# A change to a kernel

A Trainium2 kernel in raw Bass. Each change is traced through the code before it is run; then its result is given, and at the end why.

## The inputs

From the reference program:

~~~python
D_MODEL = 1024
BATCH = 1
SEQ = 256
DEPTH = 2
DEC_BATCH = 8
DEC_SEQ = 4
PAST_LEN = 1024
PAGE_SIZE = 128
N_EVEN = (DEPTH + 1) // 2
N_ODD = DEPTH // 2
H_A = 8
D_A = 64
Q_BLOCK = 128
MIX_A = H_A * D_A
H_B = 4
DK_B = 128
DV_B = 128
CONV_W = 4
DELTA_CHUNK = 64
CONV_DIM = H_B * (2 * DK_B + DV_B)
MIX_B = H_B * DV_B
MIX_EVEN = MIX_A + MIX_B
EVEN_WIDTHS = (MIX_A, MIX_A, MIX_A, H_A, CONV_DIM, H_B, H_B, MIX_B)
EVEN_PROJ = MIX_A * 3 + H_A + CONV_DIM + 2 * H_B + MIX_B
D_C = 2 * D_MODEL
H_C = 8
GD_C = D_C // H_C
CHUNK_C = 128
N_GROUPS = 4
EXPERTS_PER_GROUP = 8
N_EXPERTS = N_GROUPS * EXPERTS_PER_GROUP
TOP_K_INNER = 2
D_EXPERT = 256
EPS = 1e-6
kernel_name = 'fox_deltanet_gmlp_hmoe_step'
~~~

The reference program's inputs, by name, type and shape:

~~~text
x_prompt: float32 [1, 256, 1024]
x_sample: float32 [8, 4, 1024]
cache_k: float32 [1, 80, 128, 8, 64]
cache_v: float32 [1, 80, 128, 8, 64]
cache_logf: float32 [1, 80, 128, 8]
state_delta: float32 [1, 8, 4, 128, 128]
state_conv: float32 [1, 8, 3, 1536]
page_table: int32 [8, 8]
norm_mix: float32 [2, 1024]
norm_ffn: float32 [2, 1024]
norm_final: float32 [1024]
w_in_even: float32 [1, 1024, 3600]
w_out_even: float32 [1, 1024, 1024]
fox_forget_bias: float32 [1, 8]
dn_conv_w: float32 [1, 4, 1536]
dn_a_log: float32 [1, 4]
dn_dt_bias: float32 [1, 4]
dn_norm_w: float32 [1, 128]
w_in_odd: float32 [1, 1024, 4096]
gm_ln_w: float32 [1, 2048]
gm_ln_b: float32 [1, 2048]
gm_spatial_w: float32 [1, 8, 128, 128]
gm_spatial_b: float32 [1, 8, 128]
w_out_odd: float32 [1, 2048, 1024]
moe_router_group: float32 [2, 1024, 4]
moe_router_expert: float32 [2, 1024, 32]
moe_w_gate: float32 [2, 32, 1024, 256]
moe_w_up: float32 [2, 32, 1024, 256]
moe_w_down: float32 [2, 32, 256, 1024]
~~~

## The kernel

This version passes the check below. Parts that the changes do not touch are left out, as marked.

~~~python
from contextlib import ExitStack
import concourse.bass as bass
from concourse import mybir
F32 = mybir.dt.float32
I32 = mybir.dt.int32
ALU = mybir.AluOpType
ACT = mybir.ActivationFunctionType
AX = mybir.AxisListType
P = 128
D = 1024
KD = D // P
TP, NB, QS = 256, 8, 4
TS = NB * QS
T = TP + TS
# ... lines 15 to 19 left out
HB, DB = 4, 128
# ... lines 21 to 26 left out
NE = NG * EG
# ... lines 28 to 40 left out
MSLOTS, RSLOTS = 3 * QE, 20
# ... lines 42 to 49 left out
SEMS = """x_loaded small_loaded rest_loaded pagetab_loaded ss_done rms_done h_ready hT_ps hT_dve hT_act
# ... lines 51 to 57 left out
 dl_o_ps dl_o dl_osq dl_oss_ps dl_mixed dl_vexp dl_su_ps dl_su dl_st_out
  x_new ws_loaded ws_ps ws_done   gm_v_ps gm_v gm_u_ps gm_u gm_sum gm_sq
 gm_m_ps gm_m up_home rr_rows gm_o_ps rl_ps rl_sb rt_e4x rank_ps flag_ready meta_rdy
 p_rdy p_chain pw_rdy spb_ps spb_ev g_ps xgd xga gu_ps silu act t_ps at_ev dn_ps y_ev o_ps xadd
 hot_ps hot_act side_dve wd_half wd_last part_loaded part_ps
 rr_done  out_misc s0_stored dve_chain act_chain pool_chain """.split()
class Named(dict):
    __getattr__ = dict.__getitem__
def build(nc, t):
    ctx = ExitStack()
    with ctx:
# ... lines 69 to 71 left out
        s_w = [ctx.enter_context(nc.semaphore(f"w_slot{i}")) for i in range(RSLOTS)]
        s_k = [ctx.enter_context(nc.semaphore(f"k_slot{i}")) for i in range(4)]
        s_v = [ctx.enter_context(nc.semaphore(f"v_quad{i}")) for i in range(2)]
        ps = ctx.enter_context(nc.psum_tensor("ps", [P, 8, 512], F32))
# ... lines 76 to 78 left out
        arena = sb("arena", [P, RSLOTS * UNIT + 1441])
        ring = arena[:, 0:RSLOTS * UNIT].rearrange("p (s n) -> p s n", s=RSLOTS)
# ... lines 81 to 146 left out
        A = 10692
# ... lines 148 to 168 left out
        mixT = hT
        S0 = wk(0, NB * HB, P)
# ... lines 171 to 178 left out
        vexp = wk(A, NB, P)
# ... lines 180 to 190 left out
        k4, dq4 = wk(5632, P), wk(5760, TS)
# ... lines 192 to 208 left out
        M = (RSLOTS - SLOTS) * UNIT
# ... lines 210 to 222 left out
        homes = [(cst[:, 512:1536], 4), (work[:, M + 384:M + 1408], 4), (lfp[:, :, :, :].rearrange("p a b c -> p (a b c)"), 2),
# ... lines 224 to 228 left out
        for tile_, n_pieces in homes:
            for piece in range(n_pieces):
                HOMES.append((len(HOMES) // KD, len(HOMES) % KD, tile_[:, DE * piece:DE * (piece + 1)], tile_, piece, n_pieces))
# ... lines 232 to 283 left out
        def cview(u):
            return ring[:, u % SLOTS, :].rearrange("p (c d) -> p c d", c=2)
# ... lines 286 to 291 left out
        in_slot = [[w for p, w in enumerate(SEQ) if p % RSLOTS == sl and p not in (QE, QE + 1)] for sl in range(RSLOTS)]
        def place(what):
            sl = SEQ.index(what) % RSLOTS
# ... lines 295 to 315 left out
        def wait_moe(eng, layer, r, u):
            if isinstance(r, int) and u in AT_HOME:
                eng.wait_ge(s.up_home, 16 * len(homes) * (layer + 1))
            elif isinstance(r, int):
                wait_first(eng, layer, ("unit", u))
                if RSLOTS <= u < RSLOTS + QE:
# ... lines 322 to 391 left out
        def _(sp):
            for i, (r0, n) in enumerate(TOK):
# ... lines 394 to 409 left out
            def even_used(u):
# ... lines 411 to 414 left out
                else:
                    sp.wait_ge(s.gm_o_ps, 5)
            def odd_used(j):
                if j < 8:
                    sp.wait_ge(s.gm_v_ps, v_no("s0" if j < 4 else "s1"))
                elif j < 16:
                    sp.wait_ge(s.gm_u_ps, 2 * (j - 8) + 2)
                elif j < 23:
                    sp.wait_ge(s.w_used, 3 + j - 15)
                else:
                    sp.wait_ge(s.gm_o_ps, 10)
            def place_of(u, r=0):
                q, j = u // MSLOTS, u % MSLOTS
                if j >= 2 * QE:
                    return QE * q + j - 2 * QE
                return QE * q + [w for w in range(QE) if u in (gate_no(r, q, w), up_no(r, q, w))][0]
            def moe_load(layer, r, u, which=None):
                j = u % MSLOTS
                e = place_of(u, r)
                gates = [gate_no(r, u // MSLOTS, w) for w in range(QE)]
                m = WD if j >= 2 * QE else WG if u in gates else WU
                w = m[layer, e:e + 1] if which is None else m[layer, bass.ds(which, 1)]
                load(moe_slot(r, u), w.rearrange("e (p k) f -> p (e k f)", p=P))
            def down_cols(layer, u, which, part):
                sl, cs = moe_slot(0, u), DOWN_COLS[part]
                sp.dma_start(ring[:, sl, :].rearrange("p (c d) -> p c d", c=FT)[:, :, cs],
                             WD[layer, bass.ds(which, 1)].rearrange("e (p c) d -> p (e c) d", p=P)[:, :, cs])\
                    .then_inc((s_w[sl], s.wd_half, s.wd_last)[part], 16)
            def up_half(layer, u, which, hf):
                sl, cs = moe_slot(0, u), slice(UNIT // 2 * hf, UNIT // 2 * (hf + 1))
                sp.dma_start(ring[:, sl, cs], WU[layer, bass.ds(which, 1)].rearrange("e (p k) f -> p (e k f)", p=P)[:, cs])\
                    .then_inc(s.part_loaded if hf else s_w[sl], 16)
            def first_free(layer, u):
                old = u - RSLOTS
                q, j = old // MSLOTS, old % MSLOTS
                if old in [gate_no(0, 0, w) for w in range(QE)]:
                    sp.wait_ge(s.part_ps, 6 * layer + 4)
                elif j < 2 * QE:
                    sp.wait_ge(s.gu_ps, past(layer, 0, NQ, q + 1))
                else:
                    sp.wait_ge(s.dn_ps, past(layer, 0, NQ, q + 1))
                if place_of(old) == X_EXPERT:
                    sp.wait_ge(s.hot_ps, 4 * layer + (2 if j < 2 * QE else 3))
            def round_free(layer, r, u):
                q, j = u // MSLOTS, u % MSLOTS
                if j == 0:
# ... lines 461 to 470 stand in the diff
                        c0 = KD * e + k0 - at
                        sp.dma_start(tile_[:, DE * c0:DE * (c0 + k1 - k0)],
                                     WU[layer, e:e + 1].rearrange("e (p k) f -> p (e k f)", p=P)[:, DE * k0:DE * k1])\
                            .then_inc(s.up_home, 16)
            def fill_even():
                def over_weights(*us):
                    for u in us:
                        even_used(EVEN_UNITS - SLOTS + (u - EVEN_UNITS) % SLOTS)
                        moe_load(0, 0, in_slot[u][0][1])
                over_weights(2, 3, 4, 5)
                sp.wait_ge(s.dl_oss_ps, 1)
# ... lines 482 to 500 stand in the diff
                        odd_used(ODD_UNITS - SLOTS + u)
                        moe_load(1, 0, in_slot[u][0][1])
                sp.wait_ge(s.gm_sum, 6)
                for u in (14, 15):
                    moe_load(1, 0, u)
                over_weights(0)
                sp.wait_ge(s.gm_m, mix_no(NU - 1) + 1)
                for u in (11, 12, 13, 16):
                    moe_load(1, 0, u)
                sp.wait_ge(s.out_misc, 16 * 13)
                for u in (8, 9, 10):
                    moe_load(1, 0, u)
                over_weights(1, 2, 3)
                moe_load(1, 0, 17)
                over_weights(4, 5, 6, 7)
# ... lines 516 to 522 stand in the diff
                m = WD if j >= 2 * QE else WG if u in gates else WU
                sl, cs = moe_slot(0, u), slice(UNIT // 4 * qr, UNIT // 4 * (qr + 1))
                sp.dma_start(ring[:, sl, cs], m[layer, e:e + 1].rearrange("e (p k) f -> p (e k f)", p=P)[:, cs])\
                    .then_inc(s_w[sl] if qr == 3 else s.part_loaded, 16)
            def first_loads(layer):
                for qr in range(3):
                    sp.wait_ge(s.part_ps, 6 * layer + 1 + qr)
                    for u in range(RSLOTS, RSLOTS + QE):
                        refill_quarter(layer, u, qr)
                for u in range(RSLOTS, RSLOTS + QE):
                    first_free(layer, u)
                    refill_quarter(layer, u, 3)
                for u in range(RSLOTS + QE + len(AT_HOME), MOE_UNITS):
                    if u == MSLOTS * X_TURN + len(AT_HOME):
                        sp.wait_ge(s.flag_ready, layer + 1)
                    which = None
                    if u >= MSLOTS * X_TURN:
                        which = sp.value_load(perm[0:1, place_of(u):place_of(u) + 1], min_val=0, max_val=NE - 1)
                    first_free(layer, u)
                    if u < MOE_UNITS - 2 * QE:
                        moe_load(layer, 0, u, which)
                    elif u < MOE_UNITS - QE:
                        up_half(layer, u, which, 0)
                    else:
                        if u == MOE_UNITS - QE:
                            for v in range(MOE_UNITS - 2 * QE, MOE_UNITS - QE):
                                up_half(layer, v, sp.value_load(perm[0:1, place_of(v):place_of(v) + 1], min_val=0,
                                                                max_val=NE - 1), 1)
                        down_cols(layer, u, which, 0)
                for part in (1, 2):
                    for u in range(MOE_UNITS - QE, MOE_UNITS):
                        down_cols(layer, u, sp.value_load(perm[0:1, place_of(u):place_of(u) + 1], min_val=0, max_val=NE - 1),
                                  part)
            def odd_load(j):
                load(oslot(j), odd_src[j])
            def odd_first(r):
                sp.wait_ge(s.gu_ps, past(0, r, NQ, NQ))
                for j in range(SLOTS):
                    odd_load(j)
            def final_weights(r):
                sp.wait_ge(s.gu_ps, past(1, r, NQ, NQ))
                sp.dma_start(nfw, t["norm_final"].rearrange("(o d) -> o d", o=1).partition_broadcast(P))\
                    .then_inc(s.ws_loaded, 16)
# ... lines 566 to 608 left out
            sp.dma_start(S0[:, :, :], t["state_delta"][0].rearrange("b h k v -> k (b h) v")).then_inc(s.s0_loaded, 16)
            for layer in range(2):
# ... lines 611 to 615 left out
                with sp.If(more(sp, layer) > 0):
                    with sp.Fori(1, ROUNDS) as r:
                        for u in range(MOE_UNITS):
                            round_free(layer, r, u)
                            moe_load(layer, r, u)
# ... lines 621 to 646 left out
            for j, i in enumerate(ROWS_FIRST):
# ... lines 648 to 650 left out
                sp.dma_start(dst, htok[0:m, i, :]).then_inc(s.out_misc, 16)
            sp.wait_ge(s.out_misc, 16 * 16)
# ... lines 653 to 744 left out
            pool.wait_ge(s.vpage_free, 32)
            pool.wait_ge(s_k[2], 64 * 4)
            v_load(1, 1)
            pool.wait_ge(s.dl_t_ps, inv_no(6, 1))
            nc.gpsimd.memset(wqf, 0.0).then_inc(s.pool_chain, 1)
        @block.tensor
        def _(pe):
            mm = nc.tensor.matmul
            tr = nc.tensor.transpose
            def hT_copied(n, k):
                pe.wait_ge((s.hT_dve, s.hT_act)[k % 2], 4 * n + k // 2 + 1)
            def transpose_k(n, k, tiles=ROWS_FIRST):
                if k >= 4:
                    hT_copied(n, k - 4)
                for i in tiles:
                    last = tr(ps[:, x_bank(k), P * i:P * (i + 1)], x[:, i, k::KD], ident[:, :])
                if 1 in tiles:
                    last.then_inc(s.hT_ps, 1)
            def transpose_tile(src, j, late=()):
                for k in range(KD):
                    for jj in range(j + 1) if j == 2 and k in late else (j,):
                        if j < 2 and k in late:
                            continue
                        i = ROWS_FIRST[jj]
                        last = tr(ps[:, k, P * i:P * (i + 1)], src[:, i, k::KD], ident[:, :])
                    if j == 2:
                        last.then_inc(s.hT_ps, 1)
            def spin(bank, n):
                for _ in range(n):
                    mm(ps[:, bank, 0:2 * P], ident[:, :], cum[:, 0:2 * P], start=True, stop=True)
            def out_proj(j, c):
                if c == 0:
                    wait_even(pe, 14 + j)
                w = cview(14 + j)
                for i in range(2):
                    for hf in range(2):
                        mm(ps[:, 2 * i + hf, :], mixT[:, 2 * j + c, P * i:P * (i + 1)],
                           w[:, c, 512 * hf:512 * (hf + 1)],
                           start=(j == 0 and c == 0), stop=False)
                if c == 1:
                    for e in range(2):
                        for qr in range(4):
                            last = mm(ps[TS * qr:TS * (qr + 1), 4, 0:QC], mixT[:, 2 * j + e, TP:T],
# ... lines 788 to 799 stand in the diff
                                  w[:, e, 512 * (b % 2):512 * (b % 2 + 1)], start=False, stop=e == 1)
                    last.then_inc(stop_sem, 1)
            pe.wait_ge(s.pool_chain, ident_made)
            for _ in range(20):
                mm(ps[:, 0, 0:P], ident[:, :], ident[:, :], start=True, stop=True)
            for j in range(3):
                pe.wait_ge(s.h_ready, j + 1)
                transpose_tile(htok, j)
            def small():
                pe.wait_ge(s.pool_chain, consts_made)
                pe.wait_ge(s.small_loaded, 16 * SMALL)
                pe.wait_ge(s.fz_copied, 2)
                for k in range(KD):
                    g = k % QE
                    last = mm(ps[EC * g:EC * (g + 1), 4, 0:T], wsm[:, k, :], hT[:, k, :], start=k < QE, stop=k >= QE)
                last.then_inc(s.first_ps, 1)
                tr(ps[:, 6, 0:48], cwr[0:48, :], ident[0:48, 0:48]).then_inc(s.first_ps, 1)
                for c in range(NCT):
                    last = tr(ps[:, 5, 24 * c:24 * (c + 1)], scin[0:24, P * c:P * (c + 1)], ident[0:24, 0:24])
                last.then_inc(s.first_ps, 1)
            def small_sums():
                pe.wait_ge(s.fz_copied, 4)
                for i, (r0, m) in enumerate(TOK):
                    last = mm(ps[0:m, 7, 16 * i:16 * i + 16], fzT[:, r0:r0 + m], fold[:, :], start=True, stop=True)
                last.then_inc(s.first_ps, 1)
            def norm_sums(bank, src, heads, done):
                for j in range(heads):
                    g, e = j % QE, j // QE
                    last = mm(ps[EC * g:EC * (g + 1), bank, 0:T], osel[:, 1 - e:EC + 1 - e], src[:, j, :],
                              start=e == 0, stop=j + QE >= heads)
                last.then_inc(done, 1)
            def norm_row(j):
                return bc(ident[:, EC * (j % QE) + j // QE:EC * (j % QE) + j // QE + 1], [P, P])
            def to_rows(src, i, bank):
                r0, m = TOK[i]
                for c in range(4):
                    last = tr(ps[0:m, bank, P * c:P * (c + 1)], src[:, c, r0:r0 + m], ident[:, :])
                last.then_inc(s.kv_ps, 1)
            for c in range(28):
                if c % 2 == 0:
                    wait_even(pe, c // 2)
                if c >= 4:
                    pe.wait_ge(s.proj_done, c - 3)
# ... lines 843 to 894 left out
            def pa_scores(h):
# ... lines 896 to 904 left out
                for qb, c0, nk in ((0, 0, P), (1, P, TP)):
                    last = mm(b[:, c0:c0 + nk], qkT[o:o + 64, pr, P * qb:P * (qb + 1)], qkT[o:o + 64, 4 + pr, 0:nk],
# ... lines 907 to 1140 left out
            for i, (r0, m) in enumerate(TOK):
# ... lines 1142 to 1148 left out
                    last = mm(ps[:, bank, P * h:P * (h + 1)], kdt[:, i, h, :], wv[:, i, h, :], start=True, stop=True)
                last.then_inc(s.dl_s_ps, 1)
            def from_states():
                for w in range(2):
                    for b in range(NB):
                        for h in range(HB):
                            last = mm(ps[TS * h:TS * (h + 1), 5 - w, 0:P], wqz[:, 2 * h + w, TS * b:TS * (b + 1)],
                                      S0[:, HB * b + h, :], start=b == 0, stop=b == NB - 1)
                return last
            pe.wait_ge(s.dl_w, 6)
            state_step(0, 2)
            pe.wait_ge(s.dl_qdec, 1)
            pe.wait_ge(s.s0_loaded, 16)
            from_states().then_inc(s.dl_s_ps, 1)
            pe.wait_ge(s.dl_s, 1)
            for h in range(HB):
                last = mm(ps[:, 3, P * h:P * (h + 1)], wkT[:, 1, h, :], Sp[:, 0, h, :], start=True, stop=True)
            last.then_inc(s.dl_s_ps, 1)
            pe.wait_ge(s.dl_s, 3)
            state_step(1, 2)
            def o_prompt(h):
                b = ps[:, 6 + h % 2, :]
                if h >= 2:
                    pe.wait_ge(s.dl_o, h - 1)
                for i in range(2):
                    mm(b[:, P * i:P * (i + 1)], wv[:, i, h, :], dQK[:, i, h, :], start=(i == 0), stop=False,
                       skip_group_check=True)
                mm(b[:, P:TP], Sp[:, 0, h, :], cv[:, h, P:TP], start=False, stop=False, skip_group_check=True)
            def o_sample(h):
                o, hs = ps[:, 6 + h % 2, TP:T], slice(TS * h, TS * (h + 1))
                mm(o, q4[hs, :], ident[hs, hs], start=False, stop=False, skip_group_check=True)
                mm(o, v4[hs, :], dq4[hs, :], start=False, stop=True, skip_group_check=True).then_inc(s.dl_o_ps, 1)
            o_prompt(0)
            o_prompt(1)
            pe.wait_ge(s.dl_w, 7)
            o_sample(0)
            o_sample(1)
            for h in (2, 3):
                o_prompt(h)
                o_sample(h)
            def broadcast(h):
                mm(ps[:, (5, 6, 7, 5)[h], 0:T], norm_row(h), osr[:, :], start=True,
# ... lines 1191 to 1200 stand in the diff
            pe.wait_ge(s.dl_osq, 1)
            norm_sums(6, osq, HB, s.dl_oss_ps)
            out_proj(0, 1)
            out_proj(1, 0)
            pe.wait_ge(s.dl_rms, 4)
            for h in range(3):
                broadcast(h)
# ... lines 1208 to 1225 stand in the diff
                    transpose_k(n, k, ROWS_FIRST[0:2])
                pe.wait_ge(s.x_new, 3 * n)
                pe.wait_ge(s.pool_chain, consts_made + layer + 1)
                for j in range(0, KD + 2, 2):
                    for k in (j, j + 1):
                        if k < KD:
                            transpose_k(n, k, ROWS_FIRST[2:] if k < EARLY else ROWS_FIRST)
                    for k in (j - 2, j - 1):
                        if k >= 0:
                            hT_copied(n, k)
                            last = mm(ps[0:36, 4, 0:T], wr[:, layer, k, :], hT[:, k, :], start=k == 0, stop=k == KD - 1)
                last.then_inc(s.rl_ps, 1)
                pe.wait_ge(s.rl_sb, 3 * layer + 2)
                for i in range(3):
                    last = tr(ps[:, 5, 36 * i:36 * i + 36], lgT[0:36, P * i:P * (i + 1)], ident[0:36, 0:36])
                last.then_inc(s.rl_ps, 1)
                rk = ps[:, 4, 0:3 * NE].rearrange("p (t e) -> p t e", t=3)
                mm(rk, one[0:1, :], bc(esr[0:1, :].rearrange("p (o e) -> p o e", o=1), [1, 3, NE]), start=True, stop=False,
                   skip_group_check=True)
                spin(0, 14)
                pe.wait_ge(s.rt_e4x, 2 * layer + 1)
                mm(rk[:, 0:2, :], ut, ohs[:, 0:2, :], start=False, stop=False, skip_group_check=True)
                mm(rk[:, 2, :], ut[0:TS, :], ohs[0:TS, 2, :], start=False, stop=False, skip_group_check=True)
                mm(rk[:, 1:3, :], one, bc(ohs[:, 0:1, :], [P, 2, NE]), start=False, stop=False, skip_group_check=True)
                mm(rk[:, 2, :], one, ohs[:, 1, :], start=False, stop=True, skip_group_check=True).then_inc(s.rank_ps, 1)
                for j in range(3):
                    n_ = TOK[j][1]
                    last = mm(ps[:, 1, 0:NE], one[0:n_, :], ohs[0:n_, j, :], start=j == 0, stop=j == 2)
                last.then_inc(s.rank_ps, 1)
                spin(0, 4)
                def round_(r, part, ask=None):
                    def W(sm_, per, n):
                        pe.wait_ge(sm_, past(layer, r, per, n))
                    first = isinstance(r, int)
                    def gather(q, ks):
                        for k in ks:
                            if k == 0:
                                W(s.p_rdy, NQ, q + 1)
                                if q == NQ - 1:
                                    rows_taken(q - 1)
                                elif q >= 2:
                                    W(s.xadd, 5 * NQ, 5 * (q - 1))
# ... lines 1268 to 1314 left out
                    def spread():
                        pe.wait_ge(s.meta_rdy, 2 * layer + 2)
                        rows_taken(1)
                        for a, src in enumerate((sp1, sp2, w1, w2)):
# ... lines 1319 to 1398 left out
                    def hot_in():
                        pe.wait_ge(s.side_dve, 4 * layer + 1)
                        rows_taken(X_TURN)
                        for i, (r0, m) in enumerate(TOK):
# ... lines 1403 to 1537 left out
            for ev in V_ORDER:
# ... lines 1539 to 1550 left out
                if ev == V_ORDER[1]:
                    pe.wait_ge(s.rr_rows, 1)
                    for i, (r0, m) in enumerate(TOK):
# ... lines 1554 to 1629 left out
            out_last(uT, oview(23), NU - 2, s.gm_o_ps)
            moe(1, 3)
        @block.scalar
        def _(act):
# ... lines 1634 to 1661 left out
            def norm_stats(n_):
                for j, i in enumerate(ROWS_FIRST):
                    act.wait_ge(s.x_new, 3 * (n_ - 1) + j + 1)
# ... lines 1665 to 1674 left out
            for j, i in enumerate(ROWS_FIRST):
# ... lines 1676 to 1723 left out
            def store_rows(i):
                r0, m = TOK[i]
                for nm, src in (("k", ktok), ("v", vtok)):
# ... lines 1727 to 1730 left out
                    act.dma_start(dst, src[0:m, i, :]).then_inc(s.out_misc, 16)
                dst = t["logf_prompt"][0, 0, r0:r0 + m] if i < 2 else t["logf_sample"][0].rearrange("b l h -> (b l) h")
                act.dma_start(dst, lf[0:m, i, :]).then_inc(s.out_misc, 16)
# ... lines 1734 to 1736 left out
            for h in range(HA):
# ... lines 1738 to 1740 left out
                for qb, c0, nk in ((0, 0, P), (1, P, TP)):
                    j = 2 * h + qb
                    act.wait_ge(s.pa_max, 2 * h + 2)
                    A_(pP[:, h % 2, c0:c0 + nk], b[:, c0:c0 + nk], ACT.Exp, bias=pmax[:, j:j + 1],
# ... lines 1745 to 1759 left out
            act.dma_start(t["conv_sample"][0].rearrange("b w c -> (b w) c"), cst[0:24, :]).then_inc(s.out_misc, 16)
            act.dma_start(t["conv_prompt"][0, 0], cst[24:27, :]).then_inc(s.out_misc, 16)
            def k_tile(m):
                act.wait_ge(s.kt_ps, m + 1)
                if m == 4:
                    act.wait_ge(s.out_misc, 16 * 11)
# ... lines 1766 to 1796 left out
                act.wait_ge(s.dl_tok_ps, j + 1)
                A_((ktok if j % 2 == 0 else vtok)[0:m, i, :], ps[0:m, row_bank_of(j), :], ACT.Copy).then_inc(s.dl_tok, 1)
            rows_copied(3)
            act.wait_ge(s.sa_o_ps, 4)
            for e in range(2):
                dst = mixT[64 * e:64 * e + 64, 0:NPAIR, TP + 16:TP + 32].rearrange("p c (b q) -> p c b q", b=4)
                for c in range(NPAIR):
                    src = ps[64 * e:64 * e + 64, 5, P * c:P * (c + 1)].rearrange("p (b j) -> p b j", b=4)
                    last = A_(dst[:, c], src[:, :, 8 * c + 4 * e:8 * c + 4 * e + 4], ACT.Copy)
                last.then_inc(s.sa_o, 1)
            rows_copied(4)
            rows_copied(5)
            act.wait_ge(s.dl_tok, 6)
            act.wait_ge(s.dl_scaled, 1)
            for i in range(3):
                m = TOK[i][1]
                for h in range(HB):
                    A_(kbe[0:m, i, h, :], kdt[0:m, i, h, :], ACT.Copy, scale=bex[0:m, i, h:h + 1])
                    A_(vb[0:m, i, h, :], vb[0:m, i, h, :], ACT.Copy, scale=beta[0:m, i, h:h + 1])
            act.wait_ge(s.dl_cols, 2)
            for i in range(3):
                m = TOK[i][1]
                for h in range(HB):
                    last = A_(kdt[:, i, h, :] if i < 2 else k4[TS * h:TS * (h + 1), :], kdt[0:m, i, h, :], ACT.Copy,
                              scale=kdc[0:m, i, h:h + 1])
            last.then_inc(s.dl_scaled, 1)
            for i in range(3):
                act.wait_ge(s.dl_w_ps, i + 1)
                src = ps[:, 2 * i + 1, :].rearrange("p (h c) -> p h c", h=HB)
                if i < 2:
                    A_(wkT[:, i], src, ACT.Copy).then_inc(s.dl_w, 1)
                else:
                    act.wait_ge(s.pool_chain, consts_made + 3)
                    A_(wqd[:, :, 0, :, 0:QS], src[:, :, 0:TS].rearrange("p h (b q) -> p h b q", q=QS), ACT.Copy).then_inc(s.dl_w, 1)
            act.wait_ge(s.dl_s_ps, 2)
            A_(q4, ps[:, 4, 0:P], ACT.Copy).then_inc(s.dl_w, 1)
            for h in range(HB):
                act.wait_ge(s.dl_o_ps, h + 1)
                A_(oT[:, h, :], ps[:, 6 + h % 2, 0:T], ACT.Copy).then_inc(s.dl_o, 1)
            act.wait_ge(s.dl_o, HB)
            A_(osq[:, :, :], oT[:, :, :], ACT.Square).then_inc(s.dl_osq, 1)
            act.wait_ge(s.dl_oss_ps, 1)
# ... lines 1839 to 1846 stand in the diff
                A_(lgT[0:36, 0:T], ps[0:36, 4, 0:T], ACT.Copy).then_inc(s.rl_sb, 1)
                for i in (2, 0, 1):
                    scale_rows(n_, i)
                act.wait_ge(s.rt_e4x, 2 * layer + 2)
                A_(e5, d5, ACT.Exp).then_inc(s.rl_sb, 1)
                def round_(r, part, ask=None):
                    first = isinstance(r, int)
                    def W(sm_, per, n):
                        act.wait_ge(sm_, past(layer, r, per, n))
                    def rows_in(q):
                        if first and q == 1:
                            act.wait_ge(s.meta_rdy, 2 * layer + 2)
                        for k in range(1, KD, 2):
                            W(s.g_ps, KD * NQ, KD * q + k + 1)
                            w = P + EC if first and q == X_TURN else P
                            A_(xgT[q % 2][:, k, 0:w], ps[:, row_bank(k), 0:w], ACT.Copy, scale=nw[:, n_, k:k + 1])\
                                .then_inc(s.xga, 1)
                    def turn(q):
                        if q == NQ - 2:
                            rows_in(q + 1)
                        W(s.gu_ps, NQ, q + 1)
                        if q:
                            W(s.act, NQ, q)
                        A_(sg, ps[:, q % 2, 0:DE], ACT.Silu).then_inc(s.silu, 1)
                        if first and q == X_TURN:
                            act.wait_ge(s.hot_ps, 4 * layer + 2)
                            A_(hot_sg, ps[:, (X_TURN + 1) % 2, 0:DE // QE], ACT.Silu).then_inc(s.hot_act, 1)
                        W(s.t_ps, NQ, q + 1)
                        A_(avT, ps[:, 2, 0:FT * P].rearrange("p (f c) -> p f c", f=FT), ACT.Copy)\
                            .then_inc(s.at_ev, 1)
                        if q < NQ - 2:
                            rows_in(q + 1)
                        if first and q == NQ - 1:
                            act.wait_ge(s.part_ps, 6 * layer + 5)
                        else:
                            W(s.dn_ps, NQ, q + 1)
                        A_(ysb[0], ps[:, 3, :], ACT.Copy).then_inc(s.y_ev, 1)
                        if first and q == NQ - 1:
                            W(s.dn_ps, NQ, q + 1)
                            A_(y_cols(slice(768, 1024)), ps[:, 2, 0:QC], ACT.Copy).then_inc(s.y_ev, 1)
                        if first and q == 0:
                            for a in (0, 2):
# ... lines 1889 to 1905 left out
                def opening(ready):
                    A_(fz1[:, 0:1], epsb, ACT.Sqrt)
                    for j, i in enumerate(ROWS_FIRST):
# ... lines 1909 to 1919 left out
                with act.If(again[0] > 0):
# ... lines 1921 to 1924 left out
                    opening(lambda j: act.wait_ge(s.x_new, 6 * layer + 6))
# ... lines 1926 to 1949 left out
            for c in range(NU):
# ... lines 1951 to 1961 left out
                if c == NU // 2:
                    act.wait_ge(s.gm_sum, 6)
                    act.dma_start(t["chunk_v"][0].rearrange("b l c -> (b l) c"), vrow[0:TS, 2, :]).then_inc(s.out_misc, 16)
            act.wait_ge(s.gm_o_ps, 10)
            moe(1, 3)
        @block.vector
        def _(dve):
# ... lines 1969 to 1997 left out
            for j, i in enumerate(ROWS_FIRST):
# ... lines 1999 to 2022 left out
            for i, (r0, m) in enumerate(TOK):
# ... lines 2024 to 2097 left out
            for h in range(HA + 2):
                if h < HA:
                    dve.wait_ge(s.pa_s_ps, h + 1)
                    for qb, c0, nk in ((0, 0, P), (1, P, TP)):
                        j = 2 * h + qb
                        V.tensor_reduce(pmax[:, j:j + 1], ps[:, h % 2, c0:c0 + nk], AX.X, ALU.max, negate=True)\
                            .then_inc(s.pa_max, 1)
                    for qb, c0, nk in ((0, 0, P), (1, P, TP)):
# ... lines 2106 to 2108 left out
                        V.tensor_scalar(pP[:, h % 2, c0:c0 + nk], pP[:, h % 2, c0:c0 + nk], pinv[:, j:j + 1], None,
# ... lines 2110 to 2113 left out
                if h >= 2:
                    g, o = h - 2, 64 * (h % 2)
                    dve.wait_ge(s.pa_o_ps, h - 1)
                    V.tensor_copy(mixT[o:o + 64, g // 2, 0:TP], ps[o:o + 64, 4 + g % 2, 0:TP]).then_inc(s.pa_o, 1)
# ... lines 2118 to 2122 left out
            def k_tile(m):
                dve.wait_ge(s.kt_ps, m + 1)
                if m == 5:
                    dve.wait_ge(s.out_misc, 16 * 11)
# ... lines 2127 to 2160 left out
            for grp in range(2):
# ... lines 2162 to 2183 left out
                for e in range(2):
                    dst = mixT[64 * e:64 * e + 64, 0:NPAIR, TP:TP + 16].rearrange("p c (b q) -> p c b q", b=4)
# ... lines 2186 to 2248 left out
                    .then_inc(s.dl_t, 1)
            dve.wait_ge(s.dl_t, 2 + 2 * inv_no(5, 1))
            for i in range(2):
                V.tensor_tensor(cv[:, 0:HB, P * i:P * (i + 1)], cv[:, 0:HB, P * i:P * (i + 1)], eR[:, i], ALU.mult)
            dve.wait_ge(s.pool_chain, consts_made + 3)
            V.tensor_tensor(wqd[:, :, 1, :, 0:QS], cv[:, 0:HB, TP:T].rearrange("p h (b q) -> p h b q", q=QS),
                            eR[:, 2, :, 0:TS].rearrange("p h (b q) -> p h b q", q=QS), ALU.mult).then_inc(s.dl_qdec, 1)
            hv = lambda b: ps[:, b, :].rearrange("p (h c) -> p h c", h=HB)
            for i in range(3):
                m = TOK[i][1]
                dve.wait_ge(s.dl_w_ps, i + 1)
                V.tensor_copy(wv[0:m, i], hv(2 * i)[0:m]).then_inc(s.dl_w, 1)
            dve.wait_ge(s.dl_s_ps, 1)
            V.tensor_copy(Sp[:, 0], hv(2)).then_inc(s.dl_s, 1)
            dve.wait_ge(s.dl_s_ps, 2)
            for h in range(HB):
                last = V.tensor_tensor(v4[TS * h:TS * (h + 1), :], wv[0:TS, 2, h, :], ps[TS * h:TS * (h + 1), 5, 0:P],
                                       ALU.subtract)
            last.then_inc(s.dl_s, 1)
            dve.wait_ge(s.dl_s_ps, 3)
            V.tensor_tensor(wv[:, 1], wv[:, 1], hv(3), ALU.subtract).then_inc(s.dl_s, 1)
            ch(V.tensor_tensor(Sp[:, 1], Sp[:, 0], bc(eR[:, 1, :, P - 1:P], [P, HB, P]), ALU.mult))
            dve.wait_ge(s.dl_s_ps, 4)
            V.tensor_tensor(Sp[:, 1], Sp[:, 1], hv(2), ALU.add).then_inc(s.dl_st_out, 1)
            dve.wait_ge(s.dl_s, 2)
            for b in range(NB):
                V.tensor_scalar(vexp[:, b, :], v4, bsel[:, b:b + 1], None, ALU.mult).then_inc(s.dl_vexp, 1)
            S04 = S0.rearrange("p (b h) e -> p b h e", h=HB)
            for h in range(HB):
                last = V.tensor_tensor(S04[:, :, h, :], S04[:, :, h, :],
                                       bc(eR[:, 2, h, QS - 1:TS:QS].rearrange("p (b o) -> p b o", o=1), [P, NB, P]),
                                       ALU.mult)
            ch(last)
            dve.wait_ge(s.dl_o, HB)
            V.scalar_tensor_tensor(gT, oT, onw, gT, ALU.mult, ALU.mult)
            dve.wait_ge(s.dl_rms, 3)
            V.reciprocal(osr[:, :], osr[:, :]).then_inc(s.dl_rms, 1)
            dve.wait_ge(s.dl_rms, 4)
            for h in range(HB):
                dve.wait_ge(s.dl_oss_ps, 2 + h)
                V.tensor_tensor(mixT[:, 4 + h, :], gT[:, h, :], ps[:, (5, 6, 7, 5)[h], 0:T], ALU.mult).then_inc(s.dl_mixed, 1)
            for j in range(8):
# ... lines 2291 to 2297 stand in the diff
                    xs = x[0:TS, 2, QC * qr:QC * (qr + 1)]
                    last = V.tensor_tensor(xs, xs, ps[TS * qr:TS * (qr + 1), 4, 0:QC], ALU.add)
                last.then_inc(s.x_new, 1)
                for b in range(4):
                    dve.wait_ge(s.gm_o_ps, 5 * n + b + 2)
                    xs = x[:, b // 2, 512 * (b % 2):512 * (b % 2 + 1)]
                    last = V.tensor_tensor(xs, xs, ps[:, b, :], ALU.add)
                    if b % 2:
                        last.then_inc(s.x_new, 1)
            add_out(0)
            def moe(layer, n_):
                hT_even(n_)
                dve.wait_ge(s.out_misc, 16 * 12)
                V.memset(lgT[0:36, T:3 * P], 0.0).then_inc(s.rl_sb, 1)
                inverse(n_, 1, 0, 3)
                rv4 = bc(rev[:, NE - NG:NE].rearrange("p (o c) -> p o c", o=1), [P, 3, NG])
                rv8 = bc(rev[:, NE - EG:NE].rearrange("p (o g e) -> p o g e", o=1, g=1), [P, 3, NG, EG])
                def over_groups(ap):
                    return bc(ap.rearrange("p t (g o) -> p t g o", o=1), [P, 3, NG, EG])
                dve.wait_ge(s.rl_ps, 2 * layer + 2)
                V.tensor_reduce(m4, lg4, AX.X, ALU.max)
                ch(V.tensor_reduce(v12[:, :, 0, :], groups(lg8), AX.X, ALU.max))
                V.tensor_tensor(groups(eqa), groups(lg8), over_groups(v12[:, :, 0, :]), ALU.is_equal)
                ch(V.tensor_tensor(eq4, lg4, bc(m4, [P, 3, NG]), ALU.is_equal))
                V.tensor_tensor(groups(eqa), groups(eqa), rv8, ALU.mult)
                ch(V.tensor_tensor(eq4, eq4, rv4, ALU.mult))
                V.tensor_reduce(mg, groups(eqa), AX.X, ALU.max)
                ch(V.tensor_reduce(mr, eq4, AX.X, ALU.max))
                V.tensor_tensor(groups(oh1), groups(eqa), over_groups(mg), ALU.is_equal)
                ch(V.tensor_tensor(oh4, eq4, bc(mr, [P, 3, NG]), ALU.is_equal))
                ch(V.scalar_tensor_tensor(lem, oh1, -2.0 * BIG, lg8, ALU.mult, ALU.add))
                V.tensor_reduce(v12[:, :, 1, :], groups(lem), AX.X, ALU.max)
                ch(V.tensor_tensor(groups(oh1), groups(oh1), over_groups(oh4), ALU.mult))
                ch(V.tensor_tensor(groups(eqa), groups(lem), over_groups(v12[:, :, 1, :]), ALU.is_equal))
                ch(V.tensor_tensor(groups(eqa), groups(eqa), rv8, ALU.mult))
                ch(V.tensor_reduce(mg, groups(eqa), AX.X, ALU.max))
                ch(V.tensor_tensor(groups(oh2), groups(eqa), over_groups(mg), ALU.is_equal))
                ch(V.tensor_tensor(groups(oh2), groups(oh2), over_groups(oh4), ALU.mult))
                V.tensor_tensor(ohs, oh1, oh2, ALU.add).then_inc(s.rt_e4x, 1)
                V.tensor_tensor(d5[:, :, 0:NG], lg4, bc(m4, [P, 3, NG]), ALU.subtract)
                ch(V.tensor_tensor(vp, v12, bc(oh4.rearrange("p t (a g) -> p t a g", a=1), [P, 3, 2, NG]), ALU.mult))
                ch(V.tensor_reduce(vs, vp, AX.X, ALU.add))
                ch(V.tensor_tensor(d5[:, :, NG:NG + 1], vs[:, :, 1, :], vs[:, :, 0, :], ALU.subtract))
                dve.wait_ge(s.rr_done, rms_no(n_) + 1)
                for i, (r0, m) in enumerate(TOK):
# ... lines 2343 to 2389 left out
                def round_(r, part, ask=None):
# ... lines 2391 to 2445 left out
                    def hot_places():
                        ch(V.tensor_scalar(hot_code, code[:, 0:EC], hcd, None, ALU.add))
                        for i, (r0, m) in enumerate(TOK):
# ... lines 2449 to 2452 left out
                        for i, (r0, m) in enumerate(TOK):
# ... lines 2454 to 2456 left out
                        for i, (r0, m) in enumerate(TOK):
# ... lines 2458 to 2460 left out
                        for i, (r0, m) in enumerate(TOK):
# ... lines 2462 to 2542 left out
                def opening():
# ... lines 2544 to 2546 left out
                    else:
                        dve.wait_ge(s.ws_loaded, 80)
                        for j, i in enumerate(ROWS_FIRST):
# ... lines 2550 to 2556 left out
                with dve.If(again[0] > 0):
# ... lines 2558 to 2563 left out
                    V.memset(cwc[:, 0:1], 0.0).then_inc(s.x_new, 3)
                    opening()
                with dve.Else():
                    round_(0, "end")
                    V.memset(cwc[:, 0:1], 0.0).then_inc(s.x_new, 3)
# ... lines 2569 to 2572 left out
            for i, (r0, m) in enumerate(TOK):
# ... lines 2574 to 2592 left out
            for i, (r0, m) in enumerate(TOK):
# ... lines 2594 to 2599 left out
            for i, (r0, m) in enumerate(TOK):
# ... lines 2601 to 2630 left out
OUTS = [("y_prompt", (1, TP, D)), ("y_sample", (NB, QS, D)), ("k_prompt", (1, 1, TP, HA, DA)),
        ("v_prompt", (1, 1, TP, HA, DA)), ("logf_prompt", (1, 1, TP, HA)), ("delta_prompt", (1, 1, HB, DB, DB)),
        ("conv_prompt", (1, 1, CW - 1, NCT * P)), ("k_sample", (1, NB, QS, HA, DA)), ("v_sample", (1, NB, QS, HA, DA)),
        ("logf_sample", (1, NB, QS, HA)), ("delta_sample", (1, NB, HB, DB, DB)),
# ... lines 2635 to 2650 left out
~~~

## The check

Each version is built for the chip and then run in the instruction-level simulator with its race detector on. The run must end, and the outputs must be finite and agree with the reference within bounds. A version can fail by a data race, a semaphore race, a deadlock, NaN or inf, wrong values, a read of memory that it has not written, or a refusal by the build. The simulator fills memory that was never written with NaN and refuses most reads of bytes that still belong to an earlier tile. The race detector takes semaphore waits and drains, with what follows from them, as order. Queue order serves between TensorE's matmuls and transposes, except in the row-tile case below; on another engine it does not order a compute instruction's write after an earlier compute instruction's read, whatever the distance. It also counts as data races, when nothing orders them, two engines on one PSUM bank and 32-partition quadrant, reads included; two matmuls from different row tiles of one tiling mode into one bank and quadrant; and two Pool instructions in which different Q7 cores both read or both write the same 16 partitions, the cores being counted from each operand's start partition. A wait on an engine's compute instruction covers its earlier compute instructions. Most reads of SBUF or PSUM bytes last written under another tensor's name are refused, padding included.

## Change 1, to the kernel above

~~~diff
--- before.py
+++ after.py
@@ -461,10 +461,9 @@
                     sp.wait_ge(s.gu_ps, past(layer, r, NQ, q))
                 if j == 2 * QE or u == 0:
                     sp.wait_ge(s.dn_ps, past(layer, r, NQ, q))
-            def homes_load(layer):
-                for i, (tile_, n_pieces) in enumerate(homes):
-                    if i == len(homes) - 1:
-                        sp.wait_ge(s.rl_ps, 2 * layer + 1)
+            def homes_load(layer, which):
+                for i in which:
+                    tile_, n_pieces = homes[i]
                     at = sum(n for _, n in homes[:i])
                     for e in range(at // KD, (at + n_pieces - 1) // KD + 1):
                         k0, k1 = max(at - KD * e, 0), min(at + n_pieces - KD * e, KD)
@@ -482,19 +481,23 @@
                 sp.wait_ge(s.dl_vexp, NB)
                 for u in (14, 15, 16, 17):
                     moe_load(0, 0, u)
-                over_weights(6, 7, 0)
+                over_weights(6, 7)
+                sp.wait_ge(s.dl_mixed, HB)
+                sp.wait_ge(s.out_misc, 16 * 12)
+                for u in range(18, RSLOTS):
+                    moe_load(0, 0, u)
+                homes_load(0, range(len(homes) - 1))
+                over_weights(0)
                 sp.wait_ge(s.dl_su, 8)
                 for u in (10, 11, 12, 13):
                     moe_load(0, 0, u)
+                sp.wait_ge(s.s0_stored, 16)
+                moe_load(0, 0, 8)
                 over_weights(1)
-                sp.wait_ge(s.x_new, 3)
-                sp.wait_ge(s.out_misc, 16 * 12)
-                for u in range(18, RSLOTS):
-                    moe_load(0, 0, u)
-                sp.wait_ge(s.s0_stored, 16)
-                for u in (8, 9):
-                    moe_load(0, 0, u)
-                homes_load(0)
+                sp.wait_ge(s.s0_stored, 32)
+                moe_load(0, 0, 9)
+                sp.wait_ge(s.rl_ps, 1)
+                homes_load(0, range(len(homes) - 1, len(homes)))
             def fill_odd():
                 def over_weights(*us):
                     for u in us:
@@ -516,7 +519,7 @@
                 sp.wait_ge(s.x_new, 9)
                 for u in range(18, RSLOTS):
                     moe_load(1, 0, u)
-                homes_load(1)
+                homes_load(1, range(len(homes)))
             def refill_quarter(layer, u, qr):
                 q, j, e = u // MSLOTS, u % MSLOTS, place_of(u)
                 gates = [gate_no(0, q, w) for w in range(QE)]
@@ -788,12 +791,14 @@
                                       w[:, e, QC * qr:QC * (qr + 1)],
                                       start=(j == 0 and e == 0), stop=False)
                     last.then_inc(s.w_used, 1)
-            def out_last(lhs, w, c0, stop_sem):
+            def out_last(lhs, w, c0, stop_sem, between=()):
                 for e in range(2):
                     for qr in range(4):
                         last = mm(ps[TS * qr:TS * (qr + 1), 4, 0:QC], lhs[:, c0 + e, TP:T],
                                   w[:, e, QC * qr:QC * (qr + 1)], start=False, stop=e == 1)
                 last.then_inc(stop_sem, 1)
+                for j in between:
+                    state_change(j)
                 for b in range(4):
                     for e in range(2):
                         last = mm(ps[:, b, :], lhs[:, c0 + e, P * (b // 2):P * (b // 2 + 1)],
@@ -1191,10 +1196,10 @@
                    stop=True).then_inc(s.dl_oss_ps, 1)
             def state_change(j):
                 q, h = j // HB, j % HB
-                if j >= 2:
-                    pe.wait_ge(s.dl_su, j - 1)
+                if j >= 3:
+                    pe.wait_ge(s.dl_su, j - 2)
                 hs = slice(TS * h, TS * (h + 1))
-                mm(ps[:, 6 + j % 2, :], k4[hs, :], vexp[hs, 4 * q:4 * q + 4, :], start=True,
+                mm(ps[:, 5 + j % 3, :], k4[hs, :], vexp[hs, 4 * q:4 * q + 4, :], start=True,
                    stop=True).then_inc(s.dl_su_ps, 1)
             pe.wait_ge(s.dl_st_out, 1)
             out_proj(0, 0)
@@ -1208,18 +1213,16 @@
             out_proj(1, 1)
             pe.wait_ge(s.dl_mixed, 3)
             broadcast(3)
+            out_proj(2, 0)
             pe.wait_ge(s.dl_vexp, NB)
-            state_change(0)
-            state_change(1)
             pe.wait_ge(s.dl_mixed, HB)
-            out_proj(2, 0)
-            state_change(2)
-            state_change(3)
+            for j in range(3):
+                state_change(j)
             out_proj(2, 1)
-            for j in range(4, 8):
+            for j in range(3, 6):
                 state_change(j)
             wait_even(pe, 17)
-            out_last(mixT, cview(17), 6, s.gm_o_ps)
+            out_last(mixT, cview(17), 6, s.gm_o_ps, (6, 7))
             def moe(layer, n):
                 pe.wait_ge(s.x_new, 3 * n - 1)
                 for k in range(EARLY):
@@ -1839,8 +1842,10 @@
             A_(osr[:, :], ps[:, 6, 0:T], ACT.Sqrt, scale=1.0 / DB, bias=epsb).then_inc(s.dl_rms, 1)
             act.wait_ge(s.dl_st_out, 1)
             act.dma_start(t["delta_prompt"][0, 0].rearrange("h k v -> k h v"), Sp[:, 1]).then_inc(s.out_misc, 16)
-            act.wait_ge(s.dl_su, 8)
-            act.dma_start(t["delta_sample"][0].rearrange("b h k v -> k (b h) v"), S0[:, :, :]).then_inc(s.s0_stored, 16)
+            for q in range(2):
+                act.wait_ge(s.dl_su, HB * (q + 1))
+                act.dma_start(t["delta_sample"][0, 4 * q:4 * q + 4].rearrange("b h k v -> k (b h) v"),
+                              S0[:, 4 * HB * q:4 * HB * (q + 1), :]).then_inc(s.s0_stored, 16)
             def moe(layer, n_):
                 norm_stats(n_)
                 act.wait_ge(s.rl_ps, 2 * layer + 1)
@@ -2291,7 +2296,7 @@
                 q, h = j // HB, j % HB
                 dve.wait_ge(s.dl_su_ps, j + 1)
                 V.tensor_tensor(S04[:, 4 * q:4 * q + 4, h, :], S04[:, 4 * q:4 * q + 4, h, :],
-                                ps[:, 6 + j % 2, :].rearrange("p (b e) -> p b e", b=4), ALU.add).then_inc(s.dl_su, 1)
+                                ps[:, 5 + j % 3, :].rearrange("p (b e) -> p b e", b=4), ALU.add).then_inc(s.dl_su, 1)
             def add_out(n):
                 dve.wait_ge(s.gm_o_ps, 5 * n + 1)
                 for qr in range(4):
~~~

### Trace

1. Hunks in order.
- `homes_load(layer, which)`: takes indices into `homes`; the `rl_ps` wait of 2*layer+1 before the last home is gone.
- `fill_even`: slots 18 and 19 and all homes but the last move up behind `dl_mixed` HB and `out_misc` 192. Unit 8 now waits `s0_stored` 16 and unit 9 waits 32. The last home waits `rl_ps` 1.
- `fill_odd`: `homes_load(1, range(len(homes)))`.
- `out_last`: gains `between`, calling `state_change(j)` after the bank 4 group.
- `state_change`: banks 6 and 7 become 5, 6, 7; the wait becomes `dl_su` j-2 from j=3.
- PE order: `out_proj(2, 0)` moves up, changes 0..2, 3..5, then 6 and 7 inside `out_last`.
- ACT: one delta_sample store becomes two, each incrementing `s0_stored` by 16.
- DVE: reads bank `5 + j % 3`.

2. PSUM rotation of `state_change`. Banks for j=0..7 are 5,6,7,5,6,7,5,6; DVE reads `ps[:, 5 + j % 3, :]`, the same sequence. j=3 overwrites bank 5 and waits `dl_su` 1, so DVE has finished j=0. A middle trip, j=5, waits 3, so j=2 is finished. j=7 waits 5, so j=4 (bank 6) is finished. Each PE write follows the DVE read of that bank.

3. Does j=0 collide in bank 5 with `broadcast(3)`? That broadcast writes `(5, 6, 7, 5)[3]` = 5, and DVE reads it before its fourth `dl_mixed`. PE has `pe.wait_ge(s.dl_mixed, HB)` before j=0. Banks 6 and 7 were read for the second and third `dl_mixed`. Row tiles: j uses rows TS*h, but j and j+1 write different banks, and j and j+3 are separated by DVE. No conflict.

4. The moved `out_proj(2, 0)` reads `mixT[:, 4]` with c=0, which is head 0, written before `dl_mixed` 1; PE has passed `dl_mixed` 3. It writes banks 0 to 3 with start=False. `out_proj(2, 1)` reads indices 4 and 5 after HB. `out_last` with c0=6 reads 6 and 7, also after HB. All ready.

5. Can `between` deadlock? `out_last` first increments `gm_o_ps`, then j=6 waits `dl_su` 4 and j=7 waits 5. DVE supplies those from `dl_su_ps` 4 and 5, which were already issued. DVE then needs `dl_su_ps` 8 before `add_out(0)`, and PE issues it before banks 0..3, with no return wait. No cycle. The other two `out_last` calls have at least one printed form with the default `()`, so nothing is inserted there. `moe` transposes wait `x_new` 2, a later DVE instruction than the eight adds, so reused banks are drained.

6. The two stores. For q=0, `dl_su` 4 means j=0..3: heads 0..3 of batches 0..3, S0 indices 0..15. The source is `S0[:, 0:16, :]`. For q=1, 8 covers indices 16..31. DVE's writes for q=1 touch batches 4..7, disjoint from the first store. Source shapes and halves match the destination `t["delta_sample"][0, 4 * q:4 * q + 4]`.

7. What does the value 16 of `s0_stored` mean now? ACT executes: wait `dl_su` 4, issue store 0 with +16; wait `dl_su` 8, issue store 1 with +16. Nothing between them waits for `s0_stored` 16. SP executes `sp.wait_ge(s.s0_stored, 16)` then `moe_load(0, 0, 8)`. SP can be late here: it first passes `over_weights(0)`, then `dl_su` 8 and four loads. By the time `dl_su` is 8, store 1 is eligible too, so both stores can be in flight while SP waits for 16.

8. Is store 0 guaranteed to supply that 16 because both leave the ACT queue? The Trainium skill, on DMA, says completion is not FIFO per issuing engine, and warns that two DMAs in flight sharing one semaphore let a wait for the first one's count pass on the other's increments; it asks for one semaphore per in-flight slot. Each store spreads over up to 16 engines, each posting +1. Values such as 9 from store 0 and 7 from store 1 reach 16. No intervening wait closes this. Store 0 may then still be reading S0 when unit 8 is loaded over it.

9. Was this so before? The old single store was the semaphore's only printed increment and the wait equalled its whole count, so the wait had one meaning. Now the wait for 16 can be met by different increments. The second wait, 32, is the full total and is sound. In contrast `out_misc` 192 is reached only after delta_prompt's store, whose issue follows ACT's own `k_tile` wait of 16*11, and the next printed increments come later in the odd layer.

10. `homes_load` in `fill_odd`. Formerly the last home in layer 1 waited `rl_ps` 3. Now the nearest wait is `sp.wait_ge(s.x_new, 9)`, and no `rl_ps` wait is left. `rl_ps` 3 marks PE's router matmuls over hT in `moe(1, 3)`, which start only after `x_new` 9. The last home's tile is in left-out lines 224 to 228, so it is not named here. Yet layer 0 keeps the explicit `rl_ps` 1 for it, even behind `s0_stored` 32, and `moe` runs the same transposes and statistics in both layers. If that tile is hT or a norm scratch, the layer 1 load overwrites it in use: a likely data race, met later.

11. The early homes and slots 18 and 19 now wait `dl_mixed` HB and `out_misc` 192 instead of `x_new` 3. cst is stored by `out_misc`; the layout of the other tiles is left out, so nothing is concluded.

12. Weighing: the layer 0 wait on `s0_stored` 16 is met first, and its ambiguity follows from printed lines on both queues, with a possible read of S0 racing unit 8 behind it. The dropped `rl_ps` 3 wait is second and depends on a hidden tile. The forecast is a semaphore race on `s0_stored`; if the detector took the ACT queue as ordered, the layer 1 home load would be the next failure.

Verdict before the run: it fails with a semaphore race (chance of passing: 9 in 100).

### Result

The version failed with a semaphore race.

~~~text
SemaphoreRace: SP (I-1046) waits for semaphore $226 s0_stored >= 16, which can be met by Activation (I-14289) (incremented it to 16) and also by Activation (I-14291) (incremented it to 32): on hardware the wait may pass after either.
~~~

## Trying a fix

Step 7, with step 8, found it: I-14289 is the ACT store for q=0 (to 16), I-14291 the one for q=1 (to 32), and SP's 16 before unit 8 counts either. The second increment must follow the first's completion. Step 10's dropped rl_ps wait, likely a fault too, is restored.

~~~diff
--- before.py
+++ after.py
@@ -520,5 +520,7 @@
                 for u in range(18, RSLOTS):
                     moe_load(1, 0, u)
-                homes_load(1, range(len(homes)))
+                homes_load(1, range(len(homes) - 1))
+                sp.wait_ge(s.rl_ps, 3)
+                homes_load(1, range(len(homes) - 1, len(homes)))
             def refill_quarter(layer, u, qr):
                 q, j, e = u // MSLOTS, u % MSLOTS, place_of(u)
@@ -1844,4 +1846,6 @@
             act.dma_start(t["delta_prompt"][0, 0].rearrange("h k v -> k h v"), Sp[:, 1]).then_inc(s.out_misc, 16)
             for q in range(2):
+                if q:
+                    act.wait_ge(s.s0_stored, 16)
                 act.wait_ge(s.dl_su, HB * (q + 1))
                 act.dma_start(t["delta_sample"][0, 4 * q:4 * q + 4].rearrange("b h k v -> k (b h) v"),
~~~

ACT issues the second store only after all 16 counts of the first, so its increments are ordered after those SP's wait for 16 counts; 32 stays the total. The first store needs nothing that SP issues after its wait for 16, so no cycle arises. The layer 1 wait for rl_ps 3 stands where the kernel had it. What remains is the left-out layout: homes and slots 18 and 19 load earlier, and a hidden reader could still race. That risk is moderate. Chance of passing: 82 in 100.

The patched version passed the check.

The run confirms that holding back the second store ends the race; the patched version was not run on a chip. That wait cures the fault and gives up the overlap of the two stores. A semaphore of its own for each store would keep it, if the kernel can spare one. The restored `sp.wait_ge(s.rl_ps, 3)` takes back a part of the change on a guess about a left-out tile, and it may be more order than needed.

## Why change 1 failed

The deciding rule, from the DMA page of the Trainium skill, is the one that step 8 names. An increment beyond the awaited count is safe when it is ordered after the wait or after the increments that the wait counts; the second store's was ordered after neither. The old single store made 16 the whole count. A chip is exposed to the early wait; that unit 8 then overwrites S0 bytes still being read is likely but not run.

The trace in hindsight. Steps 7 and 8 decided it, with the right cause.

Step 9's reading of `out_misc` 192 agrees with the printed counts, though some call sites are left out: three increments in `store_rows` for each of three row tiles and the two conv stores make the eleven that `k_tile` waits for, delta_prompt's store is the twelfth, and the chunk_v store and the three final row stores complete the 16 of the last wait.

Step 5's "The other two `out_last` calls" is a miscount: the printed code has one other call, `out_last(uT, oview(23), NU - 2, s.gm_o_ps)`, and at five increments a call the waits for `gm_o_ps` 5 and 10 fit two calls in all. Its conclusion that the default `()` inserts nothing there holds.

Step 10's layer 1 doubt is not shown to be a fault. The failing run reported only `s0_stored`, and the patched version has the `rl_ps` 3 wait back, so neither run bears it out. The step rested on left-out lines and a guess about the tile; step 11 rightly left the layout open.

To carry over. When one DMA store is split into several on the same semaphore, check for every wait on an intermediate value that each increment which it does not count is ordered after the wait, or after the increments that it counts. Issuing the next DMA after a wait on the earlier one gives that order, and a semaphore for each DMA removes the question.
